# A change to a kernel

A Trainium2 kernel in Tile for eight cores. Each change is traced through the code before it is run; then its result is given, and at the end why.

## The inputs

From the reference program:

~~~python
D_MODEL = 1024
BATCH = 1
SEQ = 512
DEPTH = 2
GRID_W = 64
HEAD_DIM = 64
EPS = 1e-6
NA_HEADS = 6
NA_WIN_H = 8
NA_WIN_W = 16
A_WIDTH = NA_HEADS * HEAD_DIM
MLA_HEADS = 6
MLA_Q_RANK = 256
MLA_KV_RANK = 128
MLA_NOPE = 64
MLA_ROPE = 32
MLA_QK = MLA_NOPE + MLA_ROPE
MLA_V = 64
B_WIDTH = MLA_HEADS * MLA_V
ROPE_THETA = 10000.0
Q_BLOCK = 128
CONV_GROUPS = 4
CONV_CH = CONV_GROUPS * HEAD_DIM
CONV_W = 3
C_WIDTH = CONV_CH
D_MIX = A_WIDTH + B_WIDTH + C_WIDTH
IN_SIZES = (A_WIDTH, A_WIDTH, A_WIDTH, MLA_Q_RANK, MLA_KV_RANK, MLA_ROPE, C_WIDTH, C_WIDTH, C_WIDTH)
IN_COLS = sum(IN_SIZES)
N_EXPERTS = 16
EXPERT_FF = 1024
CAPACITY_FACTOR = 2
kernel_name = 'hybrid_natten_mla_shortconv_ec_moe'
_drawn_inputs = setup_float32
def setup_float32(seed: int = 0) -> dict:
    key = jax.random.key(0)
    ks = jax.random.split(key, 22)
    f32 = jnp.float32
    def nrm(k, shape, scale):
        return jax.random.normal(k, shape, f32) * scale
    def gain(k, shape):
        return 1.0 + 0.05 * jax.random.normal(k, shape, f32)
    res_scale = (2 * DEPTH) ** -0.5
    return {
        'x': nrm(ks[0], (BATCH, SEQ, D_MODEL), 1.0),
        'norm_mix': gain(ks[1], (DEPTH, D_MODEL)),
        'w_in': nrm(ks[2], (DEPTH, D_MODEL, IN_COLS), D_MODEL ** -0.5),
        'q_norm_a': gain(ks[3], (DEPTH, HEAD_DIM)),
        'k_norm_a': gain(ks[4], (DEPTH, HEAD_DIM)),
        'rpb': nrm(ks[5], (DEPTH, NA_HEADS, 2 * NA_WIN_H - 1, 2 * NA_WIN_W - 1), 0.1),
        'cq_norm': gain(ks[6], (DEPTH, MLA_Q_RANK)),
        'w_uq': nrm(ks[7], (DEPTH, MLA_Q_RANK, MLA_HEADS * MLA_QK), MLA_Q_RANK ** -0.5),
        'ckv_norm': gain(ks[8], (DEPTH, MLA_KV_RANK)),
        'w_ukv': nrm(ks[9], (DEPTH, MLA_KV_RANK, MLA_HEADS * (MLA_NOPE + MLA_V)), MLA_KV_RANK ** -0.5),
        'q_norm_b': gain(ks[10], (DEPTH, MLA_QK)),
        'k_norm_b': gain(ks[11], (DEPTH, MLA_QK)),
        'conv_w': nrm(ks[12], (DEPTH, CONV_W, CONV_CH), CONV_W ** -0.5),
        'out_norm': gain(ks[13], (DEPTH, D_MIX)),
        'w_out': nrm(ks[14], (DEPTH, D_MIX, D_MODEL), D_MIX ** -0.5 * res_scale),
        'norm_ffn': gain(ks[15], (DEPTH, D_MODEL)),
        'w_router': nrm(ks[16], (DEPTH, D_MODEL, N_EXPERTS), D_MODEL ** -0.5),
        'b_router': nrm(ks[17], (DEPTH, N_EXPERTS), 0.01),
        'w_gate': nrm(ks[18], (DEPTH, N_EXPERTS, D_MODEL, EXPERT_FF), D_MODEL ** -0.5),
        'w_up': nrm(ks[19], (DEPTH, N_EXPERTS, D_MODEL, EXPERT_FF), D_MODEL ** -0.5),
        'w_down': nrm(ks[20], (DEPTH, N_EXPERTS, EXPERT_FF, D_MODEL), EXPERT_FF ** -0.5),
    }
def setup_float32(seed=0):
    import zlib
    import numpy as np
    out = dict(_drawn_inputs(seed))
    spreads = {}
    factors = {'b_router': 22.387}
    for name, (base, spread) in spreads.items():
        noise = np.random.default_rng([zlib.crc32(name.encode()), seed]).standard_normal(out[name].shape)
        drawn = base * np.exp(spread * noise) if base else spread * noise
        out[name] = jnp.asarray(drawn.astype(out[name].dtype))
    for name, factor in factors.items():
        out[name] = (out[name] * factor).astype(out[name].dtype)
    return out
def setup_inputs():
    return {k: jnp.asarray(v).astype(jnp.bfloat16) for k, v in setup_float32(0).items()}
~~~

## The kernel

This version passes the check below. Parts that the changes do not touch are left out, as marked.

~~~python
import ml_dtypes
import numpy as np
import concourse.bass as bass
from concourse import mybir
F32 = mybir.dt.float32
BF = mybir.dt.bfloat16
ALU = mybir.AluOpType
AF = mybir.ActivationFunctionType
AX = mybir.AxisListType
ALL = ("core_a", "core_b", "hbm")
GROUPS = [list(range(8))]
NEG = -30000.0
# ... lines 13 to 17 left out
def _consts():
# ... lines 19 to 21 left out
    ident = np.eye(128, dtype=np.float32)
    iota = np.broadcast_to(np.arange(64, dtype=np.float32), (128, 64))
    cl, r = lo // 8, lo % 8
    krsel = np.zeros((128, 64), np.float32)
    for i in range(32):
        krsel[i, i] = 1.0
# ... lines 28 to 35 left out
    BO = (hi[:, None] == hi[None, :]).astype(np.float32)
    I2 = (lo[:, None] == np.arange(64)[None, :]).astype(np.float32)
    R = np.arange(8)
# ... lines 39 to 46 left out
    T = np.arange(4)[None, :] * 128 + p[:, None]
# ... lines 48 to 57 left out
def bc(ap, n):
    return ap.unsqueeze(len(ap.shape)).to_broadcast(list(ap.shape) + [n])
def kernel(tc, ins, outs):
    nc = tc.nc
    V, A, G, SP = nc.vector, nc.scalar, nc.gpsimd, nc.sync
# ... lines 63 to 72 left out
    def dap(name, off, dims):
        return bass.AP(ins[name], off, dims)
    def sync_dep(a, b):
        tc.add_manual_dep(a.ins, b.ins.name, mybir.DependencyInfo(mybir.DependencyClass.Sync, mybir.DependencyReason.DATA), reason="pace")
    with tc.sbuf_pool(name="sb", bufs=1) as sb, tc.sbuf_pool(name="wk", bufs=2) as wk, tc.sbuf_pool(name="f2p", bufs=4) as f2p, tc.sbuf_pool(name="rg", bufs=NRING) as rg, tc.psum_pool(name="pp", bufs=7) as pp, tc.psum_pool(name="pw", bufs=1) as pw:
        def ps(dt=F32):
            return pp.tile([128, 512 if dt == F32 else 1024], dt, name="ps", tag="ps")
        def f2(name):
            return f2p.tile([128, 512], F32, name=name, tag="f2")
# ... lines 82 to 89 left out
        ring = {}
# ... lines 91 to 96 left out
        def load_unit(u):
            w = rg.tile([128, 8, 512], BF, name="ring", tag="ring")
# ... lines 99 to 109 left out
            elif u[0] == "na":
# ... lines 111 to 113 left out
                for t in range(3):
                    ds.append(wdma(w[:, :, 192 + t * 32:224 + t * 32], src[:, :, bass.ds(pid * 32 + (1568 + t * 256), 32)]))
            elif u[0] == "w_down":
                src = ins["w_down"][l, u[2]].rearrange("(k p) f -> p k f", p=128)
                for dh in range(2):
                    o = dh * 512 + u[3] * 256
                    ds.append(wdma(w[:, :, dh * 256:dh * 256 + 256], src[:, :, o:o + 256]))
            else:
                src = ins[u[0]][l, u[2]].rearrange("(k p) f -> p k f", p=128)
                for q in range(2):
                    ds.append(wdma(w[:, 4 * q:4 * q + 4, :], src[:, 4 * q:4 * q + 4, u[3] * 512:u[3] * 512 + 512]))
            ring[u] = w
            return ds
        def prefetch(n, gate=None):
            for _ in range(n):
                if nxt[0] < len(units):
                    ds = load_unit(units[nxt[0]])
                    if gate is not None:
                        for d in ds[:4]:
                            sync_dep(d, gate)
                        gate = None
                    nxt[0] += 1
        A.preload_act_table_set("natural_log_exp_and_others")
        xb = sb.tile([128, 512], BF, name="xb")
        xv = ins["x"][0].rearrange("(r n c) (h f) -> n h c r f", r=8, n=8, c=8, h=2)
        cf = sb.tile([128, cf_np.shape[1]], F32, name="cf")
        grow = sb.tile([128, 2, 2, 512], BF, name="grow")
        cbf = sb.tile([128, cbf_np.shape[1]], BF, name="cbf")
        A.dma_start(out=xb[0:64, :], in_=xv[bass.ds(pid, 1), 0].squeeze(0))
        A.dma_start(out=xb[64:128, :], in_=xv[bass.ds(pid, 1), 1].squeeze(0))
        SP.dma_start(out=cf[:, 0:136], in_=cf_d[:, 0:136])
# ... lines 145 to 150 stand in the diff
            SP.dma_start(out=w16[:, l], in_=dap("rpb", l * 2790, [[31, 8], [465, 6], [1, 248]]))
        oneh = sb.tile([8, 56], BF, name="oneh")
        SP.dma_start(out=oneh[:], in_=oneh_d[:, :])
        prefetch(1, gd)
        prc = sb.tile([6, 128], BF, name="prc")
        pq = sb.tile([128, 6], F32, name="pq")
        G.dma_start(out=prc[0:4, :], in_=ins["cq_norm"][:, :].rearrange("l (h p) -> (l h) p", p=128))
        G.dma_start(out=prc[4:6, :], in_=ins["ckv_norm"][:, :])
        wuq_b = sb.tile([128, 2, 2, 96], BF, name="wuq_b")
        for l in range(2):
# ... lines 161 to 168 stand in the diff
        prg = sb.tile([12, 128], BF, name="prg")
        def mid_params(gate):
            d = SP.dma_start(out=rot[:, 0:256].rearrange("p (b c) -> p b c", b=4), in_=rot_d[:, :, :])
            sync_dep(d, gate)
# ... lines 173 to 184 stand in the diff
        def late_params(gate):
            d = SP.dma_start(out=cf[:, 136:], in_=cf_d[:, 136:])
            sync_dep(d, gate)
            for l in range(2):
                for z in range(2):
                    SP.dma_start(out=prg[6 * l:6 * l + 6, z * 64:z * 64 + 64], in_=dap("out_norm", l * 1024 + z * 384, [[64, 6], [1, 64]]))
            SP.dma_start(out=brow[:], in_=dap("b_router", 0, [[0, 128], [16, 2], [1, 16]]))
            for l in range(2):
                SP.dma_start(out=wr[:, l], in_=ins["w_router"][l].rearrange("(k p) e -> p k e", p=128))
            for h in range(2):
                SP.dma_start(out=grow[h * 64:(h + 1) * 64, 1], in_=dap("norm_ffn", h * 512, [[0, 64], [1024, 2], [1, 512]]))
            SP.dma_start(out=idxrow[:], in_=idxrow_d[:, :])
        J = cf[:, 0:128]
        neps, sqn, e1, e64, e96, e256, e384, ec1 = (cf[:, 128 + i:129 + i] for i in range(8))
        identf = cf[:, 136:264]
        BO = cf[:, 264:392]
# ... lines 201 to 204 left out
        ident = cbf[:, 0:128]
        iota = cbf[:, 128:192]
        krsel = cbf[0:32, 192:256]
        x = sb.tile([128, 512], F32, name="x")
        def allgather(out_ap, in_ap, pat, key="repeat"):
            with tc.collective(replica_groups=GROUPS, shared_outs=[out_ap], sems=1) as cc:
                inc = cc.remote_dma_broadcast_einops(out_ap, in_ap, remote_sem=cc.sems[0], **{key: pat})
# ... lines 212 to 218 stand in the diff
        lastexp = [None]
        class PE:
            @staticmethod
            def matmul(*a, **k):
                lastpe[0] = nc.tensor.matmul(*a, **k)
                return lastpe[0]
            @staticmethod
            def transpose(*a, **k):
                lastpe[0] = nc.tensor.transpose(*a, **k)
                return lastpe[0]
        T = PE
        def warm(n, after=None):
            with tc.issue_after(lastpe[0].ins):
                for i in range(n):
                    w = nc.tensor.matmul(wps[:], lhsT=ident, rhs=grow[:, 0].rearrange("p l f -> p (l f)")[:, 0:512], start=True, stop=True)
                    if after is not None and i == 0:
                        sync_dep(w, after)
            lastpe[0] = w
        def norm(gi, l, x):
            junk = wk.tile([128, 512], BF, name="junk", tag="junk")
            ss = wk.tile([128, 2], F32, name="ss", tag="ss")
            p = ps()
            np_ = 2 if (gi == 0 and l) else 1
            for h in range(np_):
                o = slice(h * 512 // np_, (h + 1) * 512 // np_)
                A.activation(junk[:, o], x[:, o], AF.Square, scale=1.0 / 32.0, accum_out=ss[:, h:h + 1])
                T.matmul(p[:, 0:1], lhsT=J, rhs=ss[:, h:h + 1], start=(h == 0), stop=(h == np_ - 1))
            if gi or l:
                warm(5)
            r = wk.tile([128, 1], F32, name="r", tag="r")
            rsq(r[:], p[:, 0:1], e1)
            hn = sb.tile([128, 512], BF, name="hn", tag="hn")
            V.scalar_tensor_tensor(out=hn[:], in0=x[:], scalar=r[:], in1=grow[:, gi, l, :], op0=ALU.mult, op1=ALU.mult)
            pt = ps(BF)
            for c in range(4):
                T.transpose(pt[:, c * 128:(c + 1) * 128], hn[:, c * 128:(c + 1) * 128], ident)
            hT = sb.tile([128, 4, 128], BF, name="hT", tag="hT")
            hTop[0] = V.tensor_copy(hT[:].rearrange("p c t -> p (c t)"), pt[:, 0:512])
            warm(2)
            return hn, hT
        def softmax(S, n, lsum, j):
            nm = wk.tile([128, 1], F32, name="nm", tag="nm")
            V.tensor_reduce(out=nm[:], in_=S[:, 0:n], axis=AX.X, op=ALU.max, negate=True)
            P = wk.tile([128, 512], BF, name="P", tag="P", bufs=3)
# ... lines 263 to 278 stand in the diff
        gkb = sb.tile([96, 2], F32, name="gkb")
        gcv = sb.tile([128, 4], F32, name="gcv")
# ... lines 281 to 287 stand in the diff
        V.memset(w16t[:], 0.0)
        biasM = sb.tile([128, 2, 4, 256], BF, name="biasM")
        tau = sb.tile([128, 8, 512], BF, name="tau")
        def derive_a():
            pt = ps(BF)
            T.transpose(pt[:, 0:6], prc[:], ident[0:6, 0:6])
            V.tensor_copy(pq[:], pt[:, 0:6])
            for l in range(2):
                for k in range(2):
                    A.activation(wuq[:, l, k, 0:96], wuq_b[:, l, k, :], AF.Copy, scale=pq[:, 2 * l + k:2 * l + k + 1])
                A.activation(wukv[:, l], wukv[:, l], AF.Copy, scale=pq[:, 4 + l:5 + l])
# ... lines 299 to 301 left out
        def derive_b():
            pt = ps(BF)
            T.transpose(pt[:, 0:32], prm[:], ident[0:32, 0:32])
            V.tensor_copy(pc[:], pt[:, 0:32])
            V.tensor_tensor(out=gka[:], in0=pc[0:64, 6:8], in1=pc[0:64, 8:10], op=ALU.mult)
            V.tensor_scalar(out=gka[:], in0=gka[:], scalar1=8.0, scalar2=None, op0=ALU.mult)
            V.memset(gkb[:], 96.0 ** 0.5)
# ... lines 309 to 327 stand in the diff
            for i in range(4):
# ... lines 329 to 334 stand in the diff
                V.tensor_scalar(out=tau[:, R, :], in0=idxrow[:], scalar1=idxcol[:, R:R + 1], scalar2=-1e-36, op0=ALU.is_lt, op1=ALU.mult)
        for l in range(2):
            wl, wn = ring["lat", l], ring["na", l]
            hn, hT = norm(0, l, Xp if l else xb)
            with tc.issue_after(hTop[0].ins):
                V.tensor_copy(x[:], Xp[:] if l else xb[:])
            agT = sb.tile([128, 8, 4, 128], BF, name="agT", tag="bigA")
            allgather(agT[:].rearrange("p r c t -> p r (c t)"), hT[:].rearrange("p c t -> p (c t)"), "R p f -> S p R f")
            def hk(k):
                return hT[:, k % 4, (k // 4) * 64:(k // 4) * 64 + 64]
            def ak(R, k):
                return agT[:, R, k % 4, (k // 4) * 64:(k // 4) * 64 + 64]
            if l == 0:
                mid_params(hTop[0])
                derive_a()
            P3 = ps()
            for k in range(8):
                T.matmul(P3[0:64, 0:256], lhsT=hk(k), rhs=wl[:, k, 0:256], start=(k == 0), stop=(k == 7))
# ... lines 353 to 358 stand in the diff
            A.activation(junk[64:128, 0:128], P3[64:128, 128:256], AF.Square, accum_out=st[64:128, :])
            V.tensor_copy(X[64:128, 0:32], P3[64:128, 256:288])
            rc_ = wk.tile([128, 1], F32, name="rc_", tag="rc_")
            rsq(rc_[:], st[:], neps)
            V.tensor_scalar(out=X[0:64, :], in0=P3[0:64, 0:256], scalar1=rc_[0:64, :], scalar2=sqn[0:64, :], op0=ALU.mult, op1=ALU.mult)
            V.tensor_scalar(out=X[64:128, 128:256], in0=P3[64:128, 128:256], scalar1=rc_[64:128, :], scalar2=sqn[64:128, :], op0=ALU.mult, op1=ALU.mult)
            pt = ps(BF)
            for c in range(2):
                T.transpose(pt[:, c * 128:(c + 1) * 128], X[:, c * 128:(c + 1) * 128], ident)
            cT = sb.tile([128, 256], BF, name="cT", tag="cT")
            V.tensor_copy(cT[:], pt[:, 0:256])
# ... lines 370 to 378 stand in the diff
                    for g in range(2):
                        m = T.matmul(PA[g * 64:g * 64 + 64, b * 128:b * 128 + 128], lhsT=ak(2 * b + g, k), rhs=wn[:, k, 0:128], start=(k == 0), stop=(k == 7))
                        if b == 2 and k == g == 0:
                            gate = m
            for b in range(4):
                for k in range(8):
                    for g in range(2):
                        T.matmul(PV[g * 64:g * 64 + 64, b * 128:b * 128 + 64], lhsT=ak(2 * b + g, k), rhs=wn[:, k, 128:192], start=(k == 0), stop=(k == 7))
# ... lines 387 to 394 stand in the diff
            V.tensor_reduce(out=ssa[:], in_=sqa[:].rearrange("p (j c) -> p j c", j=8), axis=AX.X, op=ALU.add)
# ... lines 396 to 412 stand in the diff
            for b in range(4):
                for i in range(2):
                    T.transpose(pta[0:64, i * 512 + b * 128:i * 512 + b * 128 + 128], ah[:, 2 * b + i, :], ident)
# ... lines 416 to 429 stand in the diff
            G.tensor_copy(vx[0:64, 0:3, :], vN[0:64, 1:4, 0, :])
            G.tensor_copy(vx[64:128, 1:4, :], vN[64:128, 0:3, 0, :])
            qk = sb.tile([128, 2, 4, 96], BF, name="qk", tag="qk")
            rp = f2("rp")
            rpv = rp[:].rearrange("p (i b c) -> p i b c", i=2, b=4)
            ssb = wk.tile([128, 8], F32, name="ssb", tag="ssb")
            for i, PX in enumerate((PQ, PK)):
                PXv = PX[:].rearrange("p (b c) -> p b c", b=4)
                sq = f2("sq")
                sqv = sq[:, 0:384].rearrange("p (b c) -> p b c", b=4)
# ... lines 440 to 457 stand in the diff
                    T.transpose(ptb[0:96, i * 512 + b * 128:i * 512 + b * 128 + 128], qk[:, i, b, :], ident)
            qTb = sb.tile([96, 512], BF, name="qTb", tag="qTb")
            kTb = sb.tile([96, 512], BF, name="kTb", tag="kTb")
            A.activation(kTb[:], ptb[0:96, 512:1024], AF.Copy, scale=gkb[:, l:l + 1])
            V.tensor_copy(qTb[:], ptb[0:96, 0:512])
            lsum = wk.tile([128, 8], F32, name="lsum", tag="lsum")
            O = ps()
            SM = [None] * 4
            def smla(b):
                SM[b] = ps()
# ... lines 468 to 498 stand in the diff
            for b in range(4):
# ... lines 500 to 515 stand in the diff
            V.tensor_tensor(out=o[:].rearrange("p b (i c) -> p (b i) c", i=2), in0=O[:].rearrange("p (j c) -> p j c", j=8), in1=bc(linv[:], 64), op=ALU.mult)
            pt = ps(BF)
            for b in range(4):
# ... lines 519 to 544 stand in the diff
            for h in range(2):
                T.matmul(pcv[:, 0:64], lhsT=oneb[:], rhs=ysq[:, h, :], start=(h == 0), stop=(h == 1))
            rcv = wk.tile([128, 64], F32, name="rcv", tag="rcv")
            rsq(rcv[:], pcv[:, 0:64], e256)
# ... lines 549 to 565 stand in the diff
            L = ps()
            for d in range(2):
                for k in range(8):
                    T.matmul(L[d * 64:d * 64 + 64, 0:16], lhsT=hk(k), rhs=wr[:, l, k, :], start=(k == 0), stop=(k == 7))
            warm(10)
            lg = wk.tile([128, 16], F32, name="lg", tag="lg")
            V.tensor_tensor(out=lg[:], in0=L[:, 0:16], in1=brow[:, l, :], op=ALU.add)
            nm = wk.tile([128, 1], F32, name="nm", tag="nm")
            V.tensor_reduce(out=nm[:], in_=lg[:], axis=AX.X, op=ALU.max, negate=True)
            ex = wk.tile([128, 8, 2], F32, name="ex", tag="ex")
            es = wk.tile([128, 1], F32, name="es", tag="es")
            A.activation(ex[:].rearrange("p s e -> p (s e)"), lg[:], AF.Exp, bias=nm[:], accum_out=es[:])
            rs = wk.tile([128, 1], F32, name="rs", tag="rs")
            V.reciprocal(out=rs[:], in_=es[:])
            affp = sb.tile([128, 8], F32, name="affp", tag="affp")
            for e in range(2):
                V.tensor_scalar(out=affp[e * 64:e * 64 + 64, :], in0=ex[e * 64:e * 64 + 64, :, e], scalar1=rs[e * 64:e * 64 + 64, :], scalar2=None, op0=ALU.mult)
            acol = sb.tile([128, 8], F32, name="acol", tag="acol")
            allgather(acol[:], affp[:], "R p S -> S p R", key="rearrange")
            agH = sb.tile([128, 8, 512], BF, name="agH", tag="bigB")
            allgather(agH[:], hn[:], "R p f -> S p R f")
            dgf = f2("dg")
            dg = dgf[:].rearrange("p (r t) -> p r t", r=8)
            gate = V.tensor_tensor(out=dg, in0=I2.unsqueeze(1).to_broadcast([128, 8, 64]), in1=bc(acol[:], 64), op=ALU.mult)
            A2 = ps()
            T.matmul(A2[:, :], lhsT=BO, rhs=dgf[:], start=True, stop=True)
            rk = sb.tile([128, 2, 8], F32, name="rk", tag="rk")
            G.tensor_copy(rk[:, :, 4:8], acol[:].rearrange("p (h r) -> p h r", h=2))
            D = ps()
            Ds = sb.tile([128, 2, 2, 8], F32, name="Ds", tag="Ds")
            Sm = sb.tile([128, 8, 2, 64], BF, name="Sm", tag="Sm")
            for R in range(8):
                junk = wk.tile([128, 512], BF, name="junk", tag="junk")
                rkop = V.scalar_tensor_tensor(out=junk[:], in0=A2[:, :], scalar=acol[:, R:R + 1], in1=tau[:, R, :], op0=ALU.subtract, op1=ALU.is_gt, accum_out=rk[:, R // 4, R % 4:R % 4 + 1])
                if R in (0, 2, 4, 6):
                    warm(3, rkop)
                if R == 2:
                    gate = rkop
                if R % 4 == 3:
# ... lines 605 to 610 left out
                    else:
                        sd = sb.tile([128, 4, 2, 64], BF, name="sd", tag="sd")
                        for i in range(4):
                            for e in range(2):
                                A.activation(sd[:, i, e, :], iota, AF.Abs, scale=-1.0, bias=Ds[:, 0, e, i:i + 1])
                        A.activation(Sm[:, 0:4], sd[:], AF.Relu, scale=-1.0, bias=ec1)
            warm(3)
            depth[0] = 3
            prefetch(3 if l else 6, gate)
            depth[0] = 2
            abf = sb.tile([128, 8, 2], BF, name="abf", tag="abf")
            G.tensor_copy(abf[:].rearrange("p (h r) e -> p h e r", h=2), Ds[:, :, :, 4:8])
            xsT = sb.tile([128, 8, 128], BF, name="xsT", tag="xsT")
            for dh in range(2):
                Gp = ps()
                for c in range(4):
                    for R in range(8):
                        T.matmul(Gp[:, c * 128:c * 128 + 128], lhsT=agH[dh * 64:dh * 64 + 64, R, c * 128:c * 128 + 128], rhs=Sm[dh * 64:dh * 64 + 64, R].rearrange("p e s -> p (e s)"), start=(R == 0), stop=(R == 7))
                A.copy(xsT[:, 4 * dh:4 * dh + 2, :].rearrange("p c t -> p (c t)"), Gp[:, 0:256])
                V.tensor_copy(xsT[:, 4 * dh + 2:4 * dh + 4, :].rearrange("p c t -> p (c t)"), Gp[:, 256:512])
            Hgu = {}
            for nm_ in ("w_gate", "w_up"):
                for e in range(2):
                    H = Hgu[nm_, e] = ps()
                    for f in range(8):
                        w = ring[nm_, l, e, f // 4]
                        for k in range(8):
                            T.matmul(H[:, f * 64:f * 64 + 64], lhsT=w[:, k, (f % 4) * 128:(f % 4) * 128 + 128], rhs=xsT[:, k, e * 64:e * 64 + 64], start=(k == 0), stop=(k == 7))
            hTe = []
            for e in range(2):
                sg, vv = f2("sg"), f2("vv")
                A.activation(sg[:], Hgu["w_gate", e][:], AF.Exp, scale=-1.0)
# ... lines 643 to 649 stand in the diff
            for R in range(8):
                T.transpose(pt[:, R * 64:R * 64 + 64], Sm[0:64, R].rearrange("p e s -> p (e s)"), ident[0:64, 0:64])
            STm = sb.tile([128, 8, 64], BF, name="STm", tag="STm")
            A.copy(STm[:].rearrange("p r t -> p (r t)"), pt[:, 0:512])
            gp = ps()
            for R in range(8):
                T.matmul(gp[:, 0:2], lhsT=Sm[0:64, R].rearrange("p e s -> p (e s)"), rhs=abf[0:64, R, :], start=(R == 0), stop=(R == 7))
            gc = sb.tile([128, 1], F32, name="gc", tag="gc")
            for e in range(2):
                V.tensor_scalar(out=gc[e * 64:e * 64 + 64, :], in0=gp[e * 64:e * 64 + 64, e:e + 1], scalar1=1.0, scalar2=None, op0=ALU.mult)
# ... lines 660 to 662 left out
            Yp = [ps(), ps()]
            def down(a, f0, f1):
                for f in range(f0, f1):
                    for e in range(2):
                        T.matmul(Yp[a][e * 64:e * 64 + 64, :], lhsT=hTe[e][:, f, :], rhs=ring["w_down", l, e, a][:, f, :], start=(f == 0), stop=(f == 7))
            def combine(a):
                for S2 in range(4):
                    C = ps()
                    for S in (2 * S2, 2 * S2 + 1):
                        for dh in range(2):
                            T.matmul(C[dh * 64:dh * 64 + 64, S % 2 * 256:S % 2 * 256 + 256], lhsT=STm[:, S, :], rhs=ysg[:, a, dh * 256:dh * 256 + 256], start=True, stop=True)
                    dst = cs[:, a, 2 * S2:2 * S2 + 2, :].rearrange("p s f -> p (s f)")
                    last = (V.tensor_copy if S2 % 2 else A.copy)(dst, C[:, :])
                allgather(rc[:, a], cs[:, a], "R p S f -> S p R f", key="rearrange")
                return last
            down(0, 0, 8)
            A.activation(ysg[:, 0], Yp[0][:, :], AF.Copy, scale=gc[:])
            down(1, 0, 4)
            combine(0)
# ... lines 682 to 690 stand in the diff
                    m = T.matmul(Xp[:, o], lhsT=ident, rhs=rc[:, a, R, :], start=False, stop=(R == 7), skip_group_check=True)
                if l:
                    (V.tensor_copy if a else A.copy)(xb[:, o], Xp[:, o])
            if l == 0:
                prefetch(2, m)
            warm(3)
        fin = sb.tile([64, 8, 2, 512], BF, name="fin", tag="bigA")
        with tc.collective(replica_groups=GROUPS, shared_outs=[fin[:]], sems=1) as cc:
            inc = 0
            for h in range(2):
                inc += cc.remote_dma_broadcast_einops(fin[:, :, h, :], xb[h * 64:h * 64 + 64, :], remote_sem=cc.sems[0], repeat="R p f -> S p R f")
            cc.wait_inc(cc.sems[0], inc, acquire=[fin[:]])
        ov = outs[0][0].rearrange("(r n c) f -> n c r f", r=8, n=8, c=8)
        for n in range(8):
            (SP, A)[n % 2].dma_start(out=ov[n], in_=fin[:, n].rearrange("p h f -> p (h f)"))
~~~

## The check

Each version is built for the chip and then run in the instruction-level simulator with its race detector on. The run must end, and the outputs must be finite and agree with the reference within bounds. A version can fail by a data race, a semaphore race, a deadlock, NaN or inf, wrong values, a read of memory that it has not written, or a refusal by the build. The simulator fills memory that was never written with NaN and refuses most reads of bytes that still belong to an earlier tile. Tile gives a tile its slot at its first write; tiles of one tag take their slots in the order in which the code first writes them, while other ready work may be reordered; a deadlock over slots is found when the kernel is built.

## Change 1, to the kernel above

~~~diff
--- before.py
+++ after.py
@@ -145,6 +145,10 @@
         for h in range(2):
             gd = SP.dma_start(out=grow[h * 64:(h + 1) * 64, 0], in_=dap("norm_mix", h * 512, [[0, 64], [1024, 2], [1, 512]]))
         gd = A.dma_start(out=cbf[:], in_=cbf_d[:, :])
+        prm = sb.tile([32, 128], BF, name="prm")
+        V.memset(prm[:], 0.0)
+        A.dma_start(out=prm[14:20, 0:32], in_=ins["conv_w"][:, :, :].rearrange("l t c -> (l t) c"))
+        A.dma_start(out=prm[20:24, :], in_=dap("out_norm", 768, [[1024, 2], [128, 2], [1, 128]]))
         prefetch(1)
         w16 = sb.tile([8, 2, 6, 248], BF, name="w16", tag="bigB")
         for l in range(2):
@@ -161,8 +165,8 @@
             G.dma_start(out=wuq_b[:, l], in_=ins["w_uq"][l].rearrange("(k p) c -> p k c", p=128)[:, :, bass.ds(hd * 96, 96)])
         wukv = sb.tile([128, 2, 128], BF, name="wukv")
         G.dma_start(out=wukv[:], in_=ins["w_ukv"][:, :, bass.ds(hd * 128, 128)].rearrange("l p c -> p l c"))
-        prm = sb.tile([32, 128], BF, name="prm")
-        G.memset(prm[:], 0.0)
+        for i, nm in enumerate(("q_norm_a", "k_norm_a", "q_norm_b", "k_norm_b")):
+            G.dma_start(out=prm[6 + 2 * i:8 + 2 * i, 0:96 if i > 1 else 64], in_=ins[nm][:, :])
         rot = f2("rot")
         ropg = sb.tile([128, 2, 2, 32], BF, name="ropg")
         mask = sb.tile([128, 4, 256], BF, name="mask", tag="mask")
@@ -173,12 +177,6 @@
             for i, nm in enumerate(("q_norm_b", "k_norm_b")):
                 SP.dma_start(out=ropg[:, i], in_=dap(nm, 64, [[0, 128], [96, 2], [1, 32]]))
             SP.dma_start(out=mask[:], in_=mask_d[:, :, :])
-            SP.dma_start(out=prm[6:8, 0:64], in_=ins["q_norm_a"][:, :])
-            SP.dma_start(out=prm[8:10, 0:64], in_=ins["k_norm_a"][:, :])
-            SP.dma_start(out=prm[10:12, 0:96], in_=ins["q_norm_b"][:, :])
-            SP.dma_start(out=prm[12:14, 0:96], in_=ins["k_norm_b"][:, :])
-            SP.dma_start(out=prm[14:20, 0:32], in_=ins["conv_w"][:, :, :].rearrange("l t c -> (l t) c"))
-            SP.dma_start(out=prm[20:24, :], in_=dap("out_norm", 768, [[1024, 2], [128, 2], [1, 128]]))
         brow = sb.tile([128, 2, 16], BF, name="brow")
         wr = sb.tile([128, 2, 8, 16], BF, name="wr")
         idxrow = f2("idxrow")
@@ -212,7 +210,7 @@
                 cc.wait_inc(cc.sems[0], inc if isinstance(inc, int) else 16, acquire=[out_ap])
         def rsq(out, in_, bias, scale=1.0):
             A.activation(out, in_, AF.Ln, bias=bias, scale=scale)
-            A.activation(out, out, AF.Exp, scale=-0.5)
+            return A.activation(out, out, AF.Exp, scale=-0.5)
         wps = pw.tile([128, 512], F32, name="warm")
         lastpe = [None]
         hTop = [None]
@@ -263,16 +261,16 @@
             lastexp[0] = A.activation(P[:, 0:n], S[:, 0:n], AF.Exp, bias=nm[:], accum_out=lsum[:, j:j + 1])
             return P
         X = sb.tile([128, 256], BF, name="Xc")
-        G.memset(X[64:128, 0:128], 0.0)
+        V.memset(X[64:128, 0:128], 0.0)
         kTa = sb.tile([64, 640], BF, name="kTa")
-        G.memset(kTa[:, 0:64], 0.0)
-        G.memset(kTa[:, 576:640], 0.0)
+        V.memset(kTa[:, 0:64], 0.0)
+        V.memset(kTa[:, 576:640], 0.0)
         vx = sb.tile([128, 4, 64], BF, name="vx")
-        G.memset(vx[0:64, 3], 0.0)
-        G.memset(vx[64:128, 0], 0.0)
+        V.memset(vx[0:64, 3], 0.0)
+        V.memset(vx[64:128, 0], 0.0)
         up = sb.tile([32, 528], BF, name="up")
-        G.memset(up[:, 0:1], 0.0)
-        G.memset(up[:, 527:528], 0.0)
+        V.memset(up[:, 0:1], 0.0)
+        V.memset(up[:, 527:528], 0.0)
         pc = sb.tile([128, 32], F32, name="pc")
         pg = sb.tile([128, 12], F32, name="pg")
         gka = sb.tile([64, 2], F32, name="gka")
@@ -281,7 +279,6 @@
         dgw = sb.tile([32, 6, 32], BF, name="dgw")
         bob = sb.tile([128, 128], BF, name="bob")
         oneb = sb.tile([128, 128], BF, name="oneb")
-        G.memset(oneb[:], 1.0)
         rope = sb.tile([128, 2, 2, 4, 64], F32, name="rope")
         wuq = sb.tile([128, 2, 2, 128], BF, name="wuq")
         w16t = sb.tile([8, 2, 47, 8], BF, name="w16t")
@@ -309,19 +306,23 @@
             V.tensor_tensor(out=gkb[0:64, :], in0=pc[0:64, 10:12], in1=pc[0:64, 12:14], op=ALU.mult)
             V.tensor_scalar(out=gkb[0:64, :], in0=gkb[0:64, :], scalar1=96.0 ** 0.5, scalar2=None, op0=ALU.mult)
             V.tensor_scalar(out=gcv[:], in0=pc[:, 20:24], scalar1=16.0, scalar2=None, op0=ALU.mult)
-            for t in range(6):
+            for t in range(3):
                 G.tensor_tensor(out=dgw[:, t], in0=ident[0:32, 0:32], in1=pc[0:32, 14 + t:15 + t].to_broadcast([32, 32]), op=ALU.mult)
-        def derive_rope():
+        def derive_rope(E, l):
             rv = rot[:, 0:256].rearrange("p (b c) -> p b c", b=4)
-            for l in range(2):
+            if True:
                 for i in range(2):
                     for o0, o1, i0, i1 in ((0, 32, 0, 32), (32, 48, 16, 32), (48, 64, 0, 16)):
-                        V.tensor_tensor(out=rope[:, i, l, :, o0:o1], in0=rv[:, :, o0:o1], in1=ropg[:, i, l, i0:i1].unsqueeze(1).to_broadcast([128, 4, i1 - i0]), op=ALU.mult)
+                        E.tensor_tensor(out=rope[:, i, l, :, o0:o1], in0=rv[:, :, o0:o1], in1=ropg[:, i, l, i0:i1].unsqueeze(1).to_broadcast([128, 4, i1 - i0]), op=ALU.mult)
         def derive_c():
             pt = ps(BF)
             T.transpose(pt[:, 0:12], prg[:], ident[0:12, 0:12])
             V.tensor_scalar(out=pg[:], in0=pt[:, 0:12], scalar1=384.0 ** 0.5, scalar2=None, op0=ALU.mult)
-            G.tensor_copy(bob[:], BO)
+            V.tensor_copy(bob[:], BO)
+            V.memset(oneb[:], 1.0)
+        def derive_d():
+            for t in range(3, 6):
+                G.tensor_tensor(out=dgw[:, t], in0=ident[0:32, 0:32], in1=pc[0:32, 14 + t:15 + t].to_broadcast([32, 32]), op=ALU.mult)
         def derive_bias(l):
             V.tensor_copy(w16t[:, l, 8:39], w16[:, l, bass.ds(hd, 1), :].squeeze(1).rearrange("p (k o) -> p o k", k=8))
             pb = ps()
@@ -329,6 +330,8 @@
                 for g in range(4):
                     c = 4 * g + i
                     T.matmul(pb[32 * g:32 * g + 32, 0:256], lhsT=oneh[:, 24 - 8 * i:56 - 8 * i], rhs=w16t[:, l, 15 - c:47 - c, :].rearrange("p o k -> p (o k)"), start=(i == 0), stop=(i == 3), tile_position=(0, 32 * g))
+            return pb
+        def derive_mask(l, pb):
             V.tensor_tensor(out=biasM[:, l], in0=mask[:], in1=pb[:, 0:256].unsqueeze(1).to_broadcast([128, 4, 256]), op=ALU.add)
         def derive_tau():
             for R in range(8):
@@ -353,6 +356,8 @@
                 T.matmul(P3[64:128, 128:288], lhsT=hk(k), rhs=wl[:, k, 256:416], start=(k == 0), stop=(k == 7))
             if l:
                 warm(5)
+            else:
+                pb0 = derive_bias(0)
             st = wk.tile([128, 1], F32, name="st", tag="st")
             junk = wk.tile([128, 512], BF, name="junk", tag="junk")
             A.activation(junk[0:64, 0:256], P3[0:64, 0:256], AF.Square, accum_out=st[0:64, :])
@@ -370,9 +375,11 @@
             if l:
                 warm(8)
             else:
-                derive_rope()
+                derive_rope(V, 0)
             agL = sb.tile([128, 8, 2, 128], BF, name="agL", tag="agL")
             allgather(agL[:].rearrange("p r c t -> p r (c t)"), cT[:], "R p f -> S p R f")
+            if l == 0:
+                derive_rope(G, 1)
             PA, PV = ps(), ps()
             for b in range(4):
                 for k in range(8):
@@ -387,8 +394,6 @@
             if l == 0:
                 late_params(gate)
             prefetch(6 if l else 5, gate)
-            if l == 0:
-                derive_bias(0)
             sqa = f2("sqa")
             A.activation(sqa[:], PA[:], AF.Square)
             ssa = wk.tile([128, 8], F32, name="ssa", tag="ssa")
@@ -396,17 +401,15 @@
             ra_ = wk.tile([128, 8], F32, name="ra_", tag="ra_")
             rsq(ra_[:], ssa[:], e64)
             ah = sb.tile([128, 8, 64], BF, name="ah", tag="ah")
-            V.tensor_tensor(out=ah[:], in0=PA[:].rearrange("p (j c) -> p j c", j=8), in1=bc(ra_[:], 64), op=ALU.mult)
+            aho = V.tensor_tensor(out=ah[:], in0=PA[:].rearrange("p (j c) -> p j c", j=8), in1=bc(ra_[:], 64), op=ALU.mult)
             PQ, PK = ps(), ps()
             for b in range(4):
                 for k in range(2):
                     for g in range(2):
                         T.matmul(PQ[g * 64:g * 64 + 64, b * 128:b * 128 + 128], lhsT=agL[:, 2 * b + g, k, 0:64], rhs=wuq[:, l, k, :], start=(k == 0), stop=(k == 1))
-                for g in range(2):
-                    o = slice(g * 64, g * 64 + 64)
-                    T.matmul(PK[o, b * 128:b * 128 + 64], lhsT=agL[:, 2 * b + g, 1, 64:128], rhs=wukv[:, l, 0:64], start=True, stop=True)
-                    T.matmul(PV[o, b * 128 + 64:b * 128 + 128], lhsT=agL[:, 2 * b + g, 1, 64:128], rhs=wukv[:, l, 64:128], start=True, stop=True)
-                    T.matmul(PK[o, b * 128 + 64:b * 128 + 128], lhsT=agL[0:32, 2 * b + g, 0, 64:128], rhs=krsel, start=True, stop=True)
+                for PX, o, lt, w in ((PK, 0, (1, slice(0, 128)), wukv[:, l, 0:64]), (PV, 64, (1, slice(0, 128)), wukv[:, l, 64:128]), (PK, 64, (0, slice(0, 32)), krsel)):
+                    for g in range(2):
+                        T.matmul(PX[g * 64:g * 64 + 64, b * 128 + o:b * 128 + o + 64], lhsT=agL[lt[1], 2 * b + g, lt[0], 64:128], rhs=w, start=True, stop=True)
             if l == 0:
                 derive_b()
             pta = ps(BF)
@@ -416,14 +419,17 @@
             qTa = sb.tile([64, 512], BF, name="qTa", tag="qTa")
             A.activation(kTa[:, 64:576], pta[0:64, 512:1024], AF.Copy, scale=gka[:, l:l + 1])
             V.tensor_copy(qTa[:], pta[0:64, 0:512])
+            if l == 0:
+                with tc.issue_after(aho.ins):
+                    derive_mask(0, pb0)
+            SA = [ps(), ps()]
+            for b in range(4):
+                Sv = SA[b // 2][:, b % 2 * 256:b % 2 * 256 + 256]
+                T.matmul(Sv, lhsT=ident, rhs=biasM[:, l, b, :], start=True, stop=False)
+                T.matmul(Sv, lhsT=qTa[:, b * 128:b * 128 + 128], rhs=kTa[:, b * 128:b * 128 + 256], start=False, stop=True)
             PC = ps()
             for k in range(8):
                 T.matmul(PC[0:96, :].rearrange("p (r t) -> p r t", r=8), lhsT=wn[:, k, 192:288], rhs=agT[:, :, k % 4, (k // 4) * 64:(k // 4) * 64 + 64], start=(k == 0), stop=(k == 7))
-            SA = [ps(), ps()]
-            for b in range(4):
-                Sv = SA[b // 2][:, b % 2 * 256:b % 2 * 256 + 256]
-                T.matmul(Sv, lhsT=ident, rhs=biasM[:, l, b, :], start=True, stop=False)
-                T.matmul(Sv, lhsT=qTa[:, b * 128:b * 128 + 128], rhs=kTa[:, b * 128:b * 128 + 256], start=False, stop=True)
             PVv = PV[:].rearrange("p (b i c) -> p b i c", b=4, i=2)
             vN = sb.tile([128, 4, 2, 64], BF, name="vN", tag="vN")
             A.copy(vN[:], PVv)
@@ -440,18 +446,19 @@
                 A.activation(sqv, PXv[:, :, 0:96], AF.Square)
                 V.tensor_tensor(out=rpv[:, i], in0=PXv[:, :, 64:128], in1=rope[:, i, l], op=ALU.mult)
                 V.tensor_reduce(out=ssb[:, 4 * i:4 * i + 4], in_=sqv, axis=AX.X, op=ALU.add)
-            ccs, bcs = f2("ccs"), f2("bcs")
-            A.copy(ccs[0:32, :], PC[64:96, :])
-            A.copy(bcs[0:32, :], PC[32:64, :])
             rb = wk.tile([128, 8], F32, name="rb", tag="rb")
-            rsq(rb[:], ssb[:], e96)
+            rbo = rsq(rb[:], ssb[:], e96)
+            ccs = f2("ccs")
+            with tc.issue_after(rbo.ins):
+                A.copy(ccs[0:32, :], PC[64:96, :])
+                A.copy(ccs[32:64, :], PC[32:64, :])
             rr = f2("rr")
             rrv = rr[:, 0:256].rearrange("p (j c) -> p j c", j=8)
             rpj = rp[:].rearrange("p (j c) -> p j c", j=8)
             G.tensor_tensor(out=rrv, in0=rpj[:, :, 0:32], in1=rpj[:, :, 32:64], op=ALU.add)
             for i, PX in enumerate((PQ, PK)):
                 V.tensor_tensor(out=qk[:, i, :, 0:64], in0=PX[:].rearrange("p (b c) -> p b c", b=4)[:, :, 0:64], in1=bc(rb[:, 4 * i:4 * i + 4], 64), op=ALU.mult)
-            V.tensor_tensor(out=qk[:].rearrange("p i b c -> p (i b) c")[:, :, 64:96], in0=rrv, in1=bc(rb[:], 32), op=ALU.mult)
+            qko = V.tensor_tensor(out=qk[:].rearrange("p i b c -> p (i b) c")[:, :, 64:96], in0=rrv, in1=bc(rb[:], 32), op=ALU.mult)
             ptb = ps(BF)
             for i in range(2):
                 for b in range(4):
@@ -468,31 +475,41 @@
                 T.matmul(SM[b][:, :], lhsT=qTb[:, b * 128:b * 128 + 128], rhs=kTb[:], start=True, stop=True)
             smla(0)
             smla(1)
-            V.tensor_tensor(out=up[:, 8:520], in0=PC[0:32, :], in1=ccs[0:32, :], op=ALU.mult)
+            nma = wk.tile([128, 4], F32, name="nma", tag="nma")
+            with tc.issue_after(qko.ins):
+                for i in range(2):
+                    V.tensor_reduce(out=nma[:, 2 * i:2 * i + 2], in_=SA[i][:].rearrange("p (b k) -> p b k", b=2), axis=AX.X, op=ALU.max, negate=True)
+                V.tensor_tensor(out=up[:, 8:520], in0=PC[0:32, :], in1=ccs[0:32, :], op=ALU.mult)
             G.tensor_copy(up[:, 1:8], up[:, 512:519])
             G.tensor_copy(up[:, 520:527], up[:, 9:16])
-            nma = wk.tile([128, 4], F32, name="nma", tag="nma")
-            for i in range(2):
-                V.tensor_reduce(out=nma[:, 2 * i:2 * i + 2], in_=SA[i][:].rearrange("p (b k) -> p b k", b=2), axis=AX.X, op=ALU.max, negate=True)
-            for b in range(4):
-                P = wk.tile([128, 256], BF, name="Pa", tag="Pa")
-                pex = A.activation(P[:], SA[b // 2][:, b % 2 * 256:b % 2 * 256 + 256], AF.Exp, bias=nma[:, b:b + 1], accum_out=lsum[:, 2 * b:2 * b + 1])
-                pt = ps(BF)
-                T.transpose(pt[:, 0:128], P[:, 64:192], ident)
-                T.transpose(pt[64:128, 128:256], P[:, 0:64], ident)
-                T.transpose(pt[0:64, 128:256], P[:, 192:256], ident)
-                PT = wk.tile([128, 2, 128], BF, name="PTa", tag="PTa")
-                V.tensor_copy(PT[:].rearrange("p c t -> p (c t)"), pt[:, 0:256])
-                T.matmul(O[:, b * 128:b * 128 + 64], lhsT=PT[:, 0, :], rhs=vN[:, b, 0, :], start=True, stop=False)
-                T.matmul(O[:, b * 128:b * 128 + 64], lhsT=PT[:, 1, :], rhs=vx[:, b, :], start=False, stop=True)
+            pt = ps(BF)
+            Pas = []
+            for b in range(4):
+                P = wk.tile([128, 256], BF, name="Pa", tag="Pa", bufs=4)
+                A.activation(P[:], SA[b // 2][:, b % 2 * 256:b % 2 * 256 + 256], AF.Exp, bias=nma[:, b:b + 1], accum_out=lsum[:, 2 * b:2 * b + 1])
+                Pas.append(P)
+            for b in range(4):
+                P, z = Pas[b], b * 256
+                T.transpose(pt[:, z:z + 128], P[:, 64:192], ident)
+                T.transpose(pt[64:128, z + 128:z + 256], P[:, 0:64], ident)
+                T.transpose(pt[0:64, z + 128:z + 256], P[:, 192:256], ident)
             smla(2)
             smla(3)
-            Ps = [softmax(SM[b], 512, lsum, 2 * b + 1) for b in range(2)]
             PY = ps()
             for t in range(3):
-                T.matmul(PY[0:32, :], lhsT=dgw[:, 3 * l + t, :], rhs=up[:, 8 * t:8 * t + 512], start=(t == 0), stop=(t == 2))
+                T.matmul(PY[32:64, :], lhsT=dgw[:, 3 * l + t, :], rhs=up[:, 8 * t:8 * t + 512], start=(t == 0), stop=(t == 2), tile_position=(0, 32))
+            PTs = []
+            for h in range(2):
+                PT = wk.tile([128, 2, 2, 128], BF, name="PTa", tag="PTa")
+                V.tensor_copy(PT[:].rearrange("p b c t -> p (b c t)"), pt[:, h * 512:h * 512 + 512])
+                PTs.append(PT)
+            Ps = [softmax(SM[b], 512, lsum, 2 * b + 1) for b in range(2)]
+            for b in range(4):
+                PT = PTs[b // 2]
+                T.matmul(O[:, b * 128:b * 128 + 64], lhsT=PT[:, b % 2, 0, :], rhs=vN[:, b, 0, :], start=True, stop=False)
+                T.matmul(O[:, b * 128:b * 128 + 64], lhsT=PT[:, b % 2, 1, :], rhs=vx[:, b, :], start=False, stop=True)
             yb = sb.tile([32, 512], BF, name="yb", tag="yb")
-            V.tensor_tensor(out=yb[:], in0=PY[0:32, :], in1=bcs[0:32, :], op=ALU.mult)
+            V.tensor_tensor(out=yb[:], in0=PY[32:64, :], in1=ccs[32:64, :], op=ALU.mult)
             allgather(cvD[l][:, :, :], yb[:].rearrange("p (s f) -> p s f", s=8), "R p S f -> S R p f", key="rearrange")
             yv = sb.tile([128, 2, 64], BF, name="yv", tag="yv")
             G.dma_start(out=yv[:], in_=cvD[l][:, :, :].rearrange("(h j) p f -> (j p) h f", h=2))
@@ -500,16 +517,20 @@
                 P = Ps[b]
                 if b + 2 < 4:
                     Ps.append(softmax(SM[b + 2], 512, lsum, 2 * b + 5))
-                pt = ps(BF)
+                if b % 2 == 0:
+                    pt = ps(BF)
+                z = b % 2 * 512
                 for c in range(4):
-                    T.transpose(pt[:, c * 128:(c + 1) * 128], P[:, c * 128:(c + 1) * 128], ident)
+                    T.transpose(pt[:, z + c * 128:z + (c + 1) * 128], P[:, c * 128:(c + 1) * 128], ident)
                 PT = wk.tile([128, 4, 128], BF, name="PT", tag="PT")
                 if b % 2:
-                    A.copy(PT[:].rearrange("p c t -> p (c t)"), pt[:, 0:512])
+                    A.copy(PT[:].rearrange("p c t -> p (c t)"), pt[:, z:z + 512])
                 else:
-                    V.tensor_copy(PT[:].rearrange("p c t -> p (c t)"), pt[:, 0:512])
+                    V.tensor_copy(PT[:].rearrange("p c t -> p (c t)"), pt[:, z:z + 512])
                 for c in range(4):
                     T.matmul(O[:, b * 128 + 64:b * 128 + 128], lhsT=PT[:, c, :], rhs=vN[:, c, 1, :], start=(c == 0), stop=(c == 3))
+            if l == 0:
+                derive_c()
             linv = wk.tile([128, 8], F32, name="linv", tag="linv")
             V.reciprocal(out=linv[:], in_=lsum[:])
             o = sb.tile([128, 4, 128], BF, name="o", tag="o")
@@ -519,26 +540,12 @@
                 T.transpose(pt[:, b * 128:b * 128 + 128], o[:, b, :], ident)
             oT = sb.tile([128, 8, 64], BF, name="oT", tag="oT")
             V.tensor_copy(oT[:].rearrange("p s t -> p (s t)"), pt[:, 0:512])
-            rcO = sb.tile([128, 8, 64], BF, name="rcO", tag="rcO")
-            allgather(rcO[:], oT[:], "R p S f -> S p R f", key="rearrange")
-            if l == 0:
-                derive_c()
-                derive_bias(1)
-            sqo = wk.tile([128, 512], BF, name="junk", tag="junk")
-            sqov = sqo[:, 0:384].rearrange("p (r t) -> p r t", r=6)
-            gate = A.activation(sqov, rcO[:, 0:6, :], AF.Square)
-            po = ps()
-            for R in range(6):
-                T.matmul(po[:, 0:64], lhsT=bob[:], rhs=sqov[:, R, :], start=(R == 0), stop=(R == 5))
-            warm(4)
-            ro = wk.tile([128, 64], F32, name="ro", tag="ro")
-            rsq(ro[:], po[:, 0:64], e384)
-            mO = sb.tile([128, 6, 64], BF, name="mO", tag="mO")
-            og = f2("og")
-            ogv = og[:, 0:384].rearrange("p (r t) -> p r t", r=6)
-            V.tensor_tensor(out=ogv, in0=rcO[:, 0:6, :], in1=bc(pg[:, 6 * l:6 * l + 6], 64), op=ALU.mult)
-            mop = V.tensor_tensor(out=mO[:], in0=ogv, in1=ro[:].unsqueeze(1).to_broadcast([128, 6, 64]), op=ALU.mult)
-            prefetch(4, gate)
+            wo = [ring["out", l, dh] for dh in range(2)]
+            Y = ps()
+            T.matmul(Y[:, :], lhsT=identf, rhs=x[:], start=True, stop=False, skip_group_check=True)
+            def outp(lt, kk, stop):
+                for dh in range(2):
+                    T.matmul(Y[dh * 64:dh * 64 + 64, :], lhsT=lt, rhs=wo[dh][:, kk, :], start=False, stop=stop, skip_group_check=True)
             ysq = wk.tile([128, 2, 64], BF, name="ysq", tag="ysq")
             A.activation(ysq[:], yv[:], AF.Square)
             pcv = ps()
@@ -549,17 +556,34 @@
             yT = sb.tile([128, 2, 64], BF, name="yT", tag="yT")
             for h in range(2):
                 V.scalar_tensor_tensor(out=yT[:, h, :], in0=yv[:, h, :], scalar=gcv[:, 2 * l + h:2 * l + h + 1], in1=rcv[:], op0=ALU.mult, op1=ALU.mult)
-            wo = [ring["out", l, dh] for dh in range(2)]
-            Y = ps()
-            T.matmul(Y[:, :], lhsT=identf, rhs=x[:], start=True, stop=False, skip_group_check=True)
-            chunks = [(yT[:, h, :], 6 + h) for h in range(2)] + [(mO[:, R, :], R) for R in range(6)]
-            for i, (lt, kk) in enumerate(chunks):
-                for dh in range(2):
-                    T.matmul(Y[dh * 64:dh * 64 + 64, :], lhsT=lt, rhs=wo[dh][:, kk, :], start=False, stop=(i == 7), skip_group_check=True)
+            if l == 0:
+                pb1 = derive_bias(1)
+            rcO = sb.tile([128, 8, 64], BF, name="rcO", tag="rcO")
+            allgather(rcO[:], oT[:], "R p S f -> S p R f", key="rearrange")
+            sqo = wk.tile([128, 512], BF, name="junk", tag="junk")
+            sqov = sqo[:, 0:384].rearrange("p (r t) -> p r t", r=6)
+            gate = A.activation(sqov, rcO[:, 0:6, :], AF.Square)
+            po = ps()
+            for R in range(6):
+                T.matmul(po[:, 0:64], lhsT=bob[:], rhs=sqov[:, R, :], start=(R == 0), stop=(R == 5))
+            for h in range(2):
+                outp(yT[:, h, :], 6 + h, False)
+            ro = wk.tile([128, 64], F32, name="ro", tag="ro")
+            rsq(ro[:], po[:, 0:64], e384)
+            mO = sb.tile([128, 6, 64], BF, name="mO", tag="mO")
+            og = f2("og")
+            ogv = og[:, 0:384].rearrange("p (r t) -> p r t", r=6)
+            V.tensor_tensor(out=ogv, in0=rcO[:, 0:6, :], in1=bc(pg[:, 6 * l:6 * l + 6], 64), op=ALU.mult)
+            mop = V.tensor_tensor(out=mO[:], in0=ogv, in1=ro[:].unsqueeze(1).to_broadcast([128, 6, 64]), op=ALU.mult)
+            prefetch(4, gate)
+            for R in range(6):
+                outp(mO[:, R, :], R, R == 5)
             warm(5)
             if l == 0:
                 with tc.issue_after(mop.ins):
                     derive_tau()
+                    derive_mask(1, pb1)
+                    derive_d()
             hn, hT = norm(1, l, Y)
             with tc.issue_after(hTop[0].ins):
                 V.tensor_copy(x[:], Y[:])
@@ -643,7 +667,7 @@
                 A.activation(sg[:], sg[:], AF.Ln, bias=ec1)
                 A.activation(sg[:], sg[:], AF.Exp, scale=-1.0)
                 V.tensor_tensor(out=vv[:], in0=sg[:], in1=Hgu["w_gate", e][:], op=ALU.mult)
-                h_ = wk.tile([128, 8, 64], BF, name="hTe", tag="hTe")
+                h_ = wk.tile([128, 8, 64], BF, name="hTe", tag="PT")
                 V.tensor_tensor(out=h_[:].rearrange("p f t -> p (f t)"), in0=vv[:], in1=Hgu["w_up", e][:], op=ALU.mult)
                 hTe.append(h_)
             pt = ps(BF)
@@ -682,9 +706,9 @@
             down(1, 4, 8)
             V.tensor_scalar(out=ysg[:, 1], in0=Yp[1][:, :], scalar1=gc[:], scalar2=None, op0=ALU.mult)
             last = combine(1)
-            warm(4, last)
             Xp = ps()
             T.matmul(Xp[:, :], lhsT=identf, rhs=x[:], start=True, stop=False, skip_group_check=True)
+            warm(4, last)
             for a in range(2):
                 o = slice(a * 256, a * 256 + 256)
                 for R in range(8):
~~~

### Trace

1. Hunks in order.
   - 145/161/173: `prm` memset goes G to V; its loads go from SP to A (rows 14:20, 20:24) and G (rows 6:14).
   - 212: `rsq` returns its last instruction.
   - 263/281: seven G memsets go to V; the `oneb` memset leaves.
   - 309: `dgw` is split 0..2 / 3..5, `derive_rope` takes an engine and a layer, and `derive_c` writes `bob` and `oneb` on V.
   - 329/353/370/387: `derive_bias` returns `pb`; `derive_mask` is new; `pb0` is written after P3; rope layer 1 goes to G.
   - 396/416: PK/PV matmul order; SA moves before PC.
   - 440: `ccs` holds both conv factors; `bcs` goes.
   - 468: one `pt` for four blocks; tags Pa (bufs=4) and PTa (doubled); PY at partitions 32:64.
   - 500: `pt` is shared by two blocks; `derive_c` moves up.
   - 519/549: Y and `wo` come early; conv norm precedes rcO; `pb1` and `derive_d` move.
   - 643: `hTe` uses tag PT. 682: `warm` follows the Xp opening matmul.

2. `prm`. `V.memset(prm[:], 0.0)` is traced before every load, so each load is ordered behind it. Row formula `6 + 2 * i:8 + 2 * i`: i=0 gives 6:8 width 64, i=1 8:10 width 64, i=2 10:12 width 96, i=3 12:14 width 96. These are the removed rows and widths. `derive_b` transposes all 32 rows; rows 0:6 and 24:32 are zero. The loads carry no cast or transpose, so either queue is legal. Closed.

3. Moved memsets: `X[64:128, 0:128]`, `vx[64:128, 0]`, `up[:, 527:528]` are SBUF writes at start partitions 0 or 64, legal on V. `oneb` is now filled in `derive_c`, traced at l=0 before `lhsT=oneb[:]`; `bob` and `pg` are filled in the same call, before `po` and `og`. `derive_c` reads `prg` and `BO`, both loaded by `late_params`, called earlier. Closed.

4. Is every `dgw` column written before use? Layer 0 uses 0..2, from `derive_b`. Layer 1 uses 3..5, from `derive_d`, traced at the end of layer 0's mixing. `pc` is a single untagged tile. For rope, layer 0 is written on V and layer 1 on G; together they cover the old loop. G touches only SBUF there. Closed.

5. PSUM slots, tag "ps", 7 slots, l=0, in first-write order. After the tiles of `norm` and `derive_a` come P3, pb0 and the X `pt`; P3 and `pt` are released by evacuation. Then PA, PV, PQ, PK join pb0: 5 live. `derive_b`'s `pt` makes 6, `pta` at most 7; `pta` reads `ah`, so PA can be released by then. Does anything needed to release pb0 wait for a later tile? `derive_mask(0, pb0)` needs `mask` (loaded in `mid_params`), pb0 and `aho`, all earlier. Closed.

6. SA0 needs `biasM`, hence pb0 is already read. Live: PV, PQ, PK, SA0, SA1, PC = 6, plus `pta` until its two copies, 7. `ptb` needs `qk`; `A.copy(vN[:], PVv)` frees PV and the `qk` multiplies free PQ and PK. SM0 and SM1 follow `qTb`/`kTb`. Live at the shared `pt`: SA0, SA1, PC, SM0, SM1, pt = 6. SM2 makes 7. SM3 needs a release: the four Pa exponentials free both SA tiles, and all four fit since Pa has bufs=4. They need only `nma`, which follows `qko`, older than SM. Closed.

7. PY: pt, SM0..SM3, PY = 6, with PC gone since PY reads `up`. O is first written after PY: 7 at most, and it reads `PTs`, whose copies release `pt`. The next `pt` comes after the softmaxes that free SM0 and SM1. Later tiles are `pt`, Y, pcv, pb1, po; pb1 is released by `derive_mask(1, pb1)` after `mop`, which needs po, written within the free slots. Closed.

8. f2 pool, 4 slots. `idxrow` lives from `late_params` to `derive_tau`. `rot` is released by the G rope work, which waits only for `rot` and `ropg` data. After that: idxrow, sq, rp, sq fill four. `ccs` takes the first sq's slot after its reduce, `rr` takes the second's. Live then: idxrow, rp, ccs, rr = 4. `ccs` now lives until `yb`, but `rr` no longer competes with `bcs`. Does `rbo` depend on `ccs`? No: it reads `ssb`. Does `qko` depend on `up` or `nma`? No. `og` comes after rr, rp and ccs can be released. No cycle.

9. Shared `pt`, 1024 bf16 columns, one bank. b=0: z=0; b=2: z=512; b=3: z=768, ending at 1024. PTa copy h reads `h*512` to `h*512+512`, which as `[b, c, t]` places block 2h+b%2, halves 0 and 1; the matmuls read `PT[:, b % 2, 0/1, :]`. Matches. In the MLA loop z alternates 0 and 512, with a new tile at b=0 and b=2. Could the PE write half two while V reads half one? Both are one tensor in one bank, and Tile orders same-bank pairs of different engines. The Trainium skill's PSUM page says a 1- or 2-byte transpose never accumulates and clears bits only, not data, so finished halves stay; each run is even and aligned. Closed.

10. Accumulation in O: each group of columns runs start to stop before the next, first four window groups, then four MLA groups. PK/PV: every new single matmul is `start=True, stop=True`; clearing bits leaves finished data. PQ's two-k groups on g=0 and g=1 lie in different quadrants. The rewritten operand `agL[lt[1], 2 * b + g, lt[0], 64:128]` gives partitions 0:128 chunk 1, or 0:32 chunk 0, as before. Closed.

11. Y: the identity matmul opens the bank, then `outp` adds with start=False; no other tile shares Y's live bank. Stop falls on R=5. The Xp opening likewise precedes its adds, and `warm` writes only the separate `wps`. Closed.

12. PY at `[32:64]` with `tile_position=(0, 32)`: lhsT and rhs start at partition 0, output at 32, so row 0 and column 32 agree. `yb` multiplies PSUM 32:64 by `ccs[32:64]`, written by `A.copy(ccs[32:64, :], PC[32:64, :])`. One PSUM input, one SBUF input. `up` uses `ccs[0:32]` from PC[64:96]. Closed.

13. `wo = [ring["out", l, dh] ...]` now precedes `prefetch(4, gate)`. Is the key present? By then 1+1+5 = 7 units are loaded at l=0. The unit list is left out. Prefetch totals are 2+5+4+6+2+6+4+3 = 32, which is two layers of 16 (lat, na, two out, four each of gate, up, down). In an order of consumption, out is units 3 and 4; at l=1, 19 loaded plus 6 covers units 19 and 20. This fits, though the list itself is not printed.

14. Order of `w16`: `derive_bias(1)` precedes `agH` (the bigB reuse), so its read is ordered before it. pb1 has its own slot. Tag PT: `hTe` is 8*64*2 = 1024 bytes, as is PT, two slots for two tiles; layer 1's PT waits for `down`, which does not depend on it. Space: Pa +1024, PTa +1024, hTe −2048, so level.

15. Collective order is still agT, agL, cvD, rcO; `yv` waits for cvD, and `ysq` only reads `yv`. `oT`, which feeds rcO, does not need `yv`. No cross-core cycle is seen.

16. Nothing printed fails. The riskiest new access is the long-lived pb0 within seven PSUM slots, closed by `derive_mask(0, pb0)` being traced before SA's first write; next is the early `ring["out", ...]` lookup, supported by the counts. A pass is the forecast.

Verdict before the run: it passes the check (chance of passing: 83 in 100).

### Result

The version passed the check.

## Why change 1 passed

A near version deadlocked:

~~~text
concourse.bass_interp.DeadlockException: Deadlock detected!
Tile rr_573 (needed by I-574, InstTensorTensor from kernel.py::456) is waiting for a slot of tag 'f2' of pool 'f2p' (bufs=4); all of that tag's slots are held by bcs_570, ccs_569, idxrow_168, rp_555.
If the tiles on a line above must be live at the same time, raise bufs= for their tag or give some of them another tag.
Core 0, ins I-577, InstTensorTensor from kernel.py::459 deadlocked waiting for instruction I-574, InstTensorTensor from kernel.py::456 to complete in instruction I-577
[cut]
~~~

From that version to this one (the hunks that bear on the fault; 5 others are left out):

~~~diff
--- before.py
+++ after.py
@@ -496,5 +498,5 @@
             PY = ps()
             for t in range(3):
-                T.matmul(PY[0:32, :], lhsT=dgw[:, 3 * l + t, :], rhs=up[:, 8 * t:8 * t + 512], start=(t == 0), stop=(t == 2))
+                T.matmul(PY[32:64, :], lhsT=dgw[:, 3 * l + t, :], rhs=up[:, 8 * t:8 * t + 512], start=(t == 0), stop=(t == 2), tile_position=(0, 32))
             PTs = []
             for h in range(2):
@@ -508,5 +510,5 @@
                 T.matmul(O[:, b * 128:b * 128 + 64], lhsT=PT[:, b % 2, 1, :], rhs=vx[:, b, :], start=False, stop=True)
             yb = sb.tile([32, 512], BF, name="yb", tag="yb")
-            V.tensor_tensor(out=yb[:], in0=PY[0:32, :], in1=bcs[0:32, :], op=ALU.mult)
+            V.tensor_tensor(out=yb[:], in0=PY[32:64, :], in1=ccs[32:64, :], op=ALU.mult)
             allgather(cvD[l][:, :, :], yb[:].rearrange("p (s f) -> p s f", s=8), "R p S f -> S R p f", key="rearrange")
             yv = sb.tile([128, 2, 64], BF, name="yv", tag="yv")
~~~

The tightest place is the four slots of tag "f2" while the rope sums run. `idxrow = f2("idxrow")` is held until `derive_tau`, and `rp` until the `rrv` add. One of the conv factors must outlive `rr`, because `yb` reads it much later. This version allocates only `ccs = f2("ccs")` and puts both factors in it: `A.copy(ccs[0:32, :], PC[64:96, :])` and `A.copy(ccs[32:64, :], PC[32:64, :])`. So idxrow, rp and ccs leave one slot for `rr`.

The near version held the factors in two tiles, `ccs_569` and `bcs_570` in its message, both taken before `rr_573`. Its message names exactly those holders: bcs, ccs, idxrow, rp. `rr` writes from `rp`, so `rp` cannot be released before `rr` has a slot. `bcs` waits for `yb` and `ccs` for `up`; `idxrow` waits for the tau work. Likely `ccs` stays because `up` is queued behind `qko`, which reads `rr`. The stalled I-574 is the add that writes `rr`; I-577, which waits for it, fits `qko`, three lines below. The rule, that a tile gets its slot at its first write, comes from the check's text; the holders come from the message.

The shift of PY to partitions 32:64 keeps both `yb` operands on one start partition. The PSUM rule in the Trainium skill ties an output's start partition to its column tile, and `tile_position=(0, 32)` agrees.

The trace in hindsight. The forecast was right. Step 8 decided it: it counted idxrow, rp, ccs and rr as four and noted that `bcs` no longer competes. Step 1's "seven G memsets go to V" is right (X one, kTa two, vx two, up two), and step 3's "start partitions 0 or 64" also holds. Step 7 says "O is first written after PY: 7 at most", which holds with pt, four SM, PY and O. Step 13 rested on a left-out unit list and inferred the order from counts; the pass settles that lookup for this build. The pass also shows that the slots of steps 5 to 8 do not deadlock, which is found when the kernel is built. Chip behaviour was not run.

To carry over. When a change reorders tile allocations in a shared tag, list which tiles are live at each first write, and check that, if they fill every slot, at least one holder's last use does not wait, in any way, on the tile still seeking a slot.
